# A change to a kernel

A Trainium2 kernel in Tile. Each change is traced through the code before it is run; then its result is given, and at the end why.

## The inputs

From the reference program:

~~~python
D_MODEL = 1024
BATCH = 1
SEQ = 1024
DEPTH = 2
GRID_W = 64
CTX_LEN = 256
N_HEADS_A = 4
DH_A = 64
DV_A = 2 * DH_A
WIDTH_A = N_HEADS_A * DV_A
N_HEADS_B = 4
DK_B = 64
DV_B = 64
WIDTH_BK = N_HEADS_B * DK_B
WIDTH_B = N_HEADS_B * DV_B
FN_GROUPS = 4
FN_GROUP_DIM = 64
WIDTH_C = FN_GROUPS * FN_GROUP_DIM
MIX_WIDTH = WIDTH_A + WIDTH_B + WIDTH_C
PROJ_SIZES = (WIDTH_A, WIDTH_A, WIDTH_A, WIDTH_BK, WIDTH_BK, WIDTH_BK, WIDTH_B, WIDTH_B, WIDTH_C)
PROJ_WIDTH = 3 * WIDTH_A + 3 * WIDTH_BK + 2 * WIDTH_B + WIDTH_C
D_FF = 2816
CONV_W = 3
Q_BLOCK = 128
CHUNK = 64
ROPE_BASE = 10000.0
EPS = 1e-6
kernel_name = 'hybrid_diffattn_hgrn2_fnet_convffn_dit'
_drawn_inputs = setup_inputs
def setup_inputs(seed: int = 0) -> dict:
    key = jax.random.key(seed)
    ks = jax.random.split(key, 20)
    f32 = jnp.float32
    def nrm(k, shape, s):
        return s * jax.random.normal(k, shape, f32)
    return {
        'x': nrm(ks[0], (BATCH, SEQ, D_MODEL), 1.0),
        'c': nrm(ks[1], (BATCH, D_MODEL), 1.0),
        'ctx': nrm(ks[2], (BATCH, CTX_LEN, D_MODEL), 1.0),
        'c_ctx': nrm(ks[3], (D_MODEL,), 1.0),
        'w_ada': nrm(ks[4], (DEPTH, D_MODEL, 6 * D_MODEL), 0.5 * D_MODEL ** -0.5),
        'b_ada': nrm(ks[5], (DEPTH, 6 * D_MODEL), 0.02),
        'norm1_w': 1.0 + nrm(ks[6], (DEPTH, D_MODEL), 0.05),
        'norm2_w': 1.0 + nrm(ks[7], (DEPTH, D_MODEL), 0.05),
        'w_in': nrm(ks[8], (DEPTH, D_MODEL, PROJ_WIDTH), D_MODEL ** -0.5),
        'lam_qk': nrm(ks[9], (DEPTH, 4, DH_A), 0.1),
        'subln_w': 1.0 + nrm(ks[10], (DEPTH, DV_A), 0.05),
        'lb_param': nrm(ks[11], (DEPTH, 2, WIDTH_BK), 0.5),
        'hgrn_norm_w': 1.0 + nrm(ks[12], (DEPTH, DV_B), 0.05),
        'w_fnet': nrm(ks[13], (DEPTH, WIDTH_C, WIDTH_C), WIDTH_C ** -0.5),
        'w_out': nrm(ks[14], (DEPTH, MIX_WIDTH, D_MODEL), MIX_WIDTH ** -0.5),
        'w_up': nrm(ks[15], (DEPTH, D_MODEL, 2 * D_FF), D_MODEL ** -0.5),
        'conv_w': jnp.array([0.0, 1.0, 0.0], f32)[None, :, None] + nrm(ks[16], (DEPTH, CONV_W, 2 * D_FF), 0.2),
        'conv_b': nrm(ks[17], (DEPTH, 2 * D_FF), 0.02),
        'w_down': nrm(ks[18], (DEPTH, D_FF, D_MODEL), D_FF ** -0.5),
        'final_norm_w': 1.0 + nrm(ks[19], (D_MODEL,), 0.05),
    }
def setup_inputs(seed=0):
    import zlib
    import numpy as np
    out = dict(_drawn_inputs(seed))
    spreads = {}
    factors = {'norm1_w': 2.907,
     'lam_qk': 8.0,
     'subln_w': 4.249,
     'hgrn_norm_w': 8.0,
     'conv_b': 6.539,
     'norm2_w': 4.65}
    for name, (base, spread) in spreads.items():
        noise = np.random.default_rng([zlib.crc32(name.encode()), seed]).standard_normal(out[name].shape)
        drawn = base * np.exp(spread * noise) if base else spread * noise
        out[name] = __import__('jax').numpy.asarray(drawn.astype(out[name].dtype))
    for name, factor in factors.items():
        out[name] = (out[name] * factor).astype(out[name].dtype)
    return out
~~~

## The kernel

This version passes the check below. Parts that the changes do not touch are left out, as marked.

~~~python
import math
from contextlib import ExitStack
import concourse.bass as bass
import concourse.tile as tile
from concourse import mybir
from concourse._compat import with_exitstack
F32 = mybir.dt.float32
BF16 = mybir.dt.bfloat16
F32R = mybir.dt.float32r
AF = mybir.ActivationFunctionType
ALU = mybir.AluOpType
AX = mybir.AxisListType
PSUM = bass.MemoryType.PSUM
P = 128
D = 1024
KD = D // P
CTX = 256
LAT = 1024
T = CTX + LAT
DEPTH = 2
NH = 4
DH = 64
CH = 64
NLEV = 7
SG = 256
EB, AHEAD, PC = 2, 1, 1
DFF = 2816
NF = DFF // P
EPS = 1e-6
LAT_CH = [(256, 512), (768, 512)]
CTX_CH = [(0, 256)]
SM = {}
_n = 0
for _l in range(DEPTH):
    for _name, _w in (("b_ada", 48), ("n1", 8), ("n2", 8), ("cw", 132), ("cb", 44), ("sub", 1), ("hg", 1), ("lb", 4)):
        SM[_name, _l] = _n
        _n += _w
SM["fin"] = _n
SM["c"] = _n + 8
NSM = _n + 24
CST = {}
# ... lines 42 to 45 left out
NCST = _n
ROPE_ORDER = [*range(0, 16), *range(32, 48), *range(16, 32), *range(48, 64)]
W_TILES = [*range(8), *range(12, 18), *range(20, 24)]
WT = {n: i for i, n in enumerate(W_TILES)}
def segs(chunks):
    return [(t0 + a, SG) for t0, n in chunks for a in range(0, n, SG)]
def cap(t, off, *dims):
    a = t[:, :] if len(t.shape) == 2 else t
    return bass.AP(a.tensor, a.offset + off, [list(a.ap[0])] + [list(d) for d in dims])
@with_exitstack
def backbone(ctx: ExitStack, tc: tile.TileContext, xt, cvec, wada, wada0, win, winv, wout, wup, wdown, wfn,
             small, lam4, cst, rope, dft, chm, out, dbg=None):
    nc = tc.nc
    V, S, G, PE, DMA = nc.vector, nc.scalar, nc.gpsimd, nc.tensor, nc.sync
    cp = ctx.enter_context(tc.tile_pool(name="const", bufs=1))
    wp = ctx.enter_context(tc.tile_pool(name="w", bufs=3))
    dp = ctx.enter_context(tc.tile_pool(name="dram", bufs=1, space=bass.MemoryType.DRAM))
    cs = cp.tile([P, NCST], F32, name="cs")
    sm = cp.tile([P, NSM], F32, name="sm")
    DMA.dma_start(out=sm, in_=small)
    DMA.dma_start(out=cs, in_=cst)
    def C(name):
        o, w = CST[name]
        return cs[:, o:o + w]
    ident, ones, bdiag = C("id"), C("ones"), C("bd")
    eps_t = cp.tile([P, 1], F32, name="eps_t")
    V.memset(eps_t, EPS)
    one_t = cp.tile([P, 1], F32, name="one_t")
    V.memset(one_t, 1.0)
    vd = [dp.tile([3, T, 256], F32, name=f"vd{l}") for l in range(DEPTH)]
    pj = [dp.tile([NH, 2, P, T], F32, name=f"pj{l}") for l in range(DEPTH)]
    ud = [dp.tile([2, P, T], F32, name=f"ud{l}") for l in range(DEPTH)]
    mgd = [dp.tile([8, P, T], F32, name=f"mgd{l}") for l in range(DEPTH)]
    xsd = dp.tile([KD, P, T], F32, name="xsd")
    csd = dp.tile([2, D], F32, name="csd")
    mod = [[cp.tile([P, 48], F32, name=f"mod{l}_{s}") for s in range(2)] for l in range(DEPTH)]
    scl = [[cp.tile([P, 16], F32, name=f"scl{l}_{s}") for s in range(2)] for l in range(DEPTH)]
    nlam = cp.tile([P, DEPTH], F32, name="nlam")
    subw = cp.tile([P, DEPTH], F32, name="subw")
    lbt = cp.tile([P, 3, 4], F32, name="lbt")
    def mark(label):
        if dbg is not None:
            dbg(label)
    def modcol(l, s, part, k):
        return mod[l][s][:, part * 8 + k: part * 8 + k + 1]
    def load_w(src, n=1024):
        raw = wp.tile([P, 1024], F32, tag="wr", bufs=2, name="wr")
        DMA.dma_start(out=raw[:, :n], in_=src)
        hi = wp.tile([P, 1024], F32R, tag="wh", name="wh")
        S.copy(out=hi[:, :n], in_=raw[:, :n])
        lo = wp.tile([P, 1024], F32R, tag="wl", bufs=2, name="wl")
        G.tensor_tensor(out=lo[:, :n], in0=raw[:, :n], in1=hi[:, :n], op=ALU.subtract)
        return hi, lo
    def terms3(kw):
        first, second = [], []
        for w, c, h in kw:
            first += [(w[0][:, c:c + P], h[0]), (w[0][:, c:c + P], h[1])]
            second.append((w[1][:, c:c + P], h[0]))
        return first + second
    def ada_tiles(pool, l, s, tiles, cb, eng_of, bufs=2):
        for n in tiles:
            raw = pool.tile([P, D], F32, tag="adaw", bufs=bufs, name="adaw")
            DMA.dma_start(out=raw, in_=wada[l, n])
            for si in s:
                acc = mod[l][si][:, n:n + 1]
                junk = pool.tile([P, D], F32, tag="adaj", bufs=1, name="adaj")
                if eng_of() is V:
                    V.scalar_tensor_tensor(out=junk, in0=raw, scalar=1.0, in1=cb[si], op0=ALU.mult, op1=ALU.mult, accum_out=acc)
                else:
                    G.tensor_tensor(out=junk, in0=raw, in1=cb[si], op=ALU.mult)
                    S.activation(out=junk, in_=junk, func=AF.Copy, accum_out=acc)
    def ada_start(pool, psp):
        row = pool.tile([2, D], F32, tag="crow", bufs=1, name="crow")
        DMA.dma_start(out=row, in_=cvec)
        S.activation(out=row, in_=row, func=AF.Silu)
        DMA.dma_start(out=csd, in_=row)
        ct = pool.tile([P, KD, 2], F32, tag="ct", bufs=1, name="ct")
        silu = S.activation(out=ct, in_=sm[:, SM["c"]:SM["c"] + 16].rearrange("p (k s) -> p k s", s=2), func=AF.Silu)
        with tc.issue_after(silu.ins):
            S.preload_act_table_set("natural_log_exp_and_others")
        for i in range(8):
            n0 = (i // 2) * 2 + (i % 2) * 8
            w = pool.tile([P, KD, 256], F32, tag="adaw", bufs=3, name="adaw")
            DMA.dma_start(out=w, in_=wada0[i])
            ps = psp.tile([2, 256], F32, tag="ada", bufs=2, name="adap")
            for k in range(KD):
                PE.matmul(ps, lhsT=ct[:, k, :], rhs=w[:, k, :], start=(k == 0), stop=(k == KD - 1))
            r = pool.tile([2, 256], F32, tag="adar", bufs=2, name="adar")
            S.copy(out=r, in_=ps)
            tp = psp.tile([P, 2, 2], F32, tag="adat", bufs=2, name="adat")
            for j in range(2):
                PE.transpose(tp[:, j, :], r[:, j * P:(j + 1) * P], ident[0:2, 0:2])
            o = SM["b_ada", 0] + n0
            for s in range(2):
                V.tensor_tensor(out=mod[0][s][:, n0:n0 + 2], in0=tp[:, :, s], in1=sm[:, o:o + 2], op=ALU.add)
                if i % 2:
                    mod_scale(0, s, 0, n0 - 8, n0 - 6)
    def ada_quarters(pool, l, s, tiles):
        part = pool.tile([P, len(s), 4, len(tiles)], F32, tag=f"part{len(s)}{len(tiles)}", bufs=1, name="part")
        for q in range(4):
            cb = []
            for si in s:
                t = pool.tile([P, 256], F32, tag=f"cq{si}", bufs=1, name="cq")
                DMA.dma_start(out=t, in_=csd[si, q * 256:(q + 1) * 256].partition_broadcast(P))
                cb.append(t)
            for i, n in enumerate(tiles):
                raw = pool.tile([P, 256], F32, tag="adaq", bufs=2, name="adaq")
                DMA.dma_start(out=raw, in_=wada[l, n, :, q * 256:(q + 1) * 256])
                for si in s:
                    junk = pool.tile([P, 256], BF16, tag="adaj", bufs=1, name="adaj")
                    V.scalar_tensor_tensor(out=junk, in0=raw, scalar=1.0, in1=cb[si], op0=ALU.mult, op1=ALU.mult,
                                           accum_out=part[:, si, q, i:i + 1])
                yield
        n0, n1 = tiles[0], tiles[-1] + 1
        for si in s:
            m = mod[l][si][:, n0:n1]
            V.tensor_tensor(out=m, in0=part[:, si, 0], in1=part[:, si, 1], op=ALU.add)
            for q in (2, 3):
                V.tensor_tensor(out=m, in0=m, in1=part[:, si, q], op=ALU.add)
            mod_bias(l, si, n0, n1)
    def load_c(pool, n):
        cb = []
        for s in range(n):
            t = pool.tile([P, D], F32, tag=f"cb{s}", bufs=1, name="cb")
            DMA.dma_start(out=t, in_=csd[s].partition_broadcast(P))
            cb.append(t)
        return cb
    def mod_bias(l, s, n0, n1):
        o = SM["b_ada", l]
        V.tensor_tensor(out=mod[l][s][:, n0:n1], in0=mod[l][s][:, n0:n1], in1=sm[:, o + n0:o + n1], op=ALU.add)
    def mod_scale(l, s, which, k0=0, k1=KD):
        o = SM["n1" if which == 0 else "n2", l]
        part = 1 if which == 0 else 4
        V.scalar_tensor_tensor(out=scl[l][s][:, which * 8 + k0:which * 8 + k1], in0=mod[l][s][:, part * 8 + k0:part * 8 + k1],
                               scalar=1.0, in1=sm[:, o + k0:o + k1], op0=ALU.add, op1=ALU.mult)
    def ranges(with_ctx):
        return [(256, 1024, 0)] + ([(0, 256, 1)] if with_ctx else [])
    class Rstd:
        def __init__(self, with_ctx, acc, tmp):
            self.lo = 0 if with_ctx else CTX
            self.with_ctx, self.acc, self.tmp, self.n = with_ctx, acc, tmp, 0
        def add(self, x, chunks=None):
            r = slice(self.lo, T)
            if self.n == 0:
                S.activation(out=self.acc[:, r], in_=x[:, r], func=AF.Square)
            else:
                sq = self.tmp()
                S.activation(out=sq[:, r], in_=x[:, r], func=AF.Square)
                V.tensor_tensor(out=self.acc[:, r], in0=self.acc[:, r], in1=sq[:, r], op=ALU.add)
            self.n += 1
        def finish(self, psp, tags=("gl", "gc"), nbuf=(3, 2)):
            acc = self.acc
            pl = psp.tile([P, 1024], F32, tag=tags[0], bufs=nbuf[0], name="ssl")
            for i, (t0, n) in enumerate(LAT_CH):
                PE.matmul(pl[:, i * 512:i * 512 + n], lhsT=ones, rhs=acc[:, t0:t0 + n], start=True, stop=True)
            if self.with_ctx:
                pc = psp.tile([P, 256], F32, tag=tags[1], bufs=nbuf[1], name="ssc")
                PE.matmul(pc, lhsT=ones, rhs=acc[:, 0:256], start=True, stop=True)
            for t0, n, s in ranges(self.with_ctx):
                S.activation(out=acc[:, t0:t0 + n], in_=(pl if s == 0 else pc), func=AF.Ln, scale=1.0 / D, bias=eps_t)
                S.activation(out=acc[:, t0:t0 + n], in_=acc[:, t0:t0 + n], func=AF.Exp, scale=-0.5)
            return acc
    def modulated(xs, rs, l, which, with_ctx, tmp, hp):
        lo = 0 if with_ctx else CTX
        hs = []
        for k in range(KD):
            t = tmp()
            hh = hp.tile([P, T], F32R, tag=f"hh{k}", name="hh")
            hl = hp.tile([P, T], F32R, tag=f"hl{k}", name="hl")
            for t0, n, s in ranges(with_ctx):
                r = slice(t0, t0 + n)
                bias = modcol(l, s, 0 if which == 0 else 3, k)
                V.scalar_tensor_tensor(out=t[:, r], in0=xs[k][:, r], scalar=scl[l][s][:, which * 8 + k:which * 8 + k + 1], in1=rs[:, r],
                                       op0=ALU.mult, op1=ALU.mult)
                if k % 2 == 0:
# ... lines 221 to 224 left out
            if k % 2:
                S.copy(out=hh[:, lo:], in_=t[:, lo:])
                G.tensor_tensor(out=hl[:, lo:], in0=t[:, lo:], in1=hh[:, lo:], op=ALU.subtract)
            hs.append((hh, hl))
        return hs
    def mixers(l, hs, hpool, xsrc, ada):
        last = l == DEPTH - 1
        lo = 256 if last else 0
        both = LAT_CH + CTX_CH
        qch = LAT_CH if last else both
        epool = tc.tile_pool(name=f"stage{l}", bufs=2, side="right")
        ep = epool.__enter__()
        with tc.tile_pool(name=f"psg{l}", bufs=3, space=PSUM) as psg:
            def gemm(nt, chunks, evac):
                w = load_w(win[l, nt])
                for t0, n in chunks:
                    ps = psg.tile([P, 512], F32, tag="g", name="g")
                    for i, (a, b) in enumerate(terms3([(w, k * P, hs[k]) for k in range(KD)])):
                        PE.matmul(ps[:, :n], lhsT=a, rhs=b[:, t0:t0 + n], start=(i == 0), stop=(i == 3 * KD - 1))
                    evac(ps[:, :n], t0, n)
            def gemm_v(j):
                ws = [load_w(winv[l, j, i]) for i in range(2)]
                terms = []
                for i, w in enumerate(ws):
                    for k in range(4):
                        for wi, hi in ((0, 0), (0, 1), (1, 0)):
                            terms.append((wi, hs[i * 4 + k][hi], w[wi][:, k * 256:(k + 1) * 256]))
                terms.sort(key=lambda x: x[0])
                for i in range(T // P):
                    ps = psg.tile([P, 512], F32, tag="g", name="gv")
                    for m, (_, a, b) in enumerate(terms):
                        PE.matmul(ps[:, :256], lhsT=a[:, i * P:(i + 1) * P], rhs=b, start=(m == 0), stop=(m == len(terms) - 1))
                    st = ep.tile([P, 512], F32, tag="st", name="st")
                    S.copy(out=st[:, :256], in_=ps[:, :256])
                    DMA.dma_start(out=vd[l][j, i * P:(i + 1) * P, :], in_=st[:, :256])
            def spill(dst):
                def f(ps, t0, n):
                    st = ep.tile([P, 512], F32, tag="st", name="st")
                    S.copy(out=st[:, :n], in_=ps)
                    DMA.dma_start(out=dst[:, t0:t0 + n], in_=st[:, :n])
                return f
            def head(h):
                gemm(4 + h, both, spill(pj[l][h, 0]))
                gemm(h, qch, spill(pj[l][h, 1]))
            with tc.tile_pool(name=f"psx{l}", bufs=5, space=PSUM) as psx:
                with tc.tile_pool(name=f"hgrn{l}", bufs=1, side="right") as gp:
# ... lines 271 to 282 left out
                zpools = [tc.tile_pool(name=f"za{l}", bufs=1, side="right")]
                zps = [zpools[0].__enter__()]
                rpool = tc.tile_pool(name=f"rope{l}", bufs=2, side="right")
                rpp = rpool.__enter__()
                zls = {}
                def ztiles(i):
                    zl = zps[i].tile([P, 2, T], F32R, tag="zl", name="zl")
                    V.memset(zl[64:128, 0, :].bitcast(F32), 0.0)
                    V.memset(zl[0:64, 1, :].bitcast(F32), 0.0)
                    zls[i] = zl
                rows = (slice(0, 64), slice(64, 128))
                def late(h):
                    zk = zps[h % 2].tile([P, 2, T], F32R, tag="zk", name="zk")
                    zq = zps[h % 2].tile([P, 2, T], F32R, tag="zq", name="zq")
                    zl = zls[h % 2]
                    for isq in range(2):
                        for t0, n in (qch if isq else CTX_CH + LAT_CH):
                            cs_ = slice(t0, t0 + n)
                            raw = rpp.tile([P, 512], F32, tag="raw", bufs=1, name="raw")
                            DMA.dma_start(out=raw[:, :n], in_=pj[l][h, isq, :, cs_])
                            if t0 >= CTX:
                                rp = rpp.tile([P, 2, 512], F32, tag="rp", bufs=1, name="rp")
                                DMA.dma_start(out=rp, in_=rope[:, :, t0 - CTX:t0 - CTX + n])
                                rot = rpp.tile([P, 512], F32, tag="rot", bufs=1, name="rot")
                                for b in range(4):
                                    DMA.dma_start(out=rot[b * 32:b * 32 + 32, :], in_=pj[l][h, isq, (b ^ 1) * 32:(b ^ 1) * 32 + 32, cs_])
                                V.tensor_tensor(out=raw, in0=raw, in1=rp[:, 0, :], op=ALU.mult)
                                G.tensor_tensor(out=rot, in0=rot, in1=rp[:, 1, :], op=ALU.mult)
                                V.tensor_tensor(out=raw, in0=raw, in1=rot, op=ALU.add)
                            hi = rpp.tile([P, 512], F32R, tag="hi", bufs=1, name="hi")
                            lw = rpp.tile([P, 512], F32R, tag="lw", bufs=1, name="lw")
                            scale = DH ** -0.5 if isq else 1.0
                            S.activation(out=hi[:, :n], in_=raw[:, :n], func=AF.Copy, scale=scale)
                            V.scalar_tensor_tensor(out=lw[:, :n], in0=raw[:, :n], scalar=scale, in1=hi[:, :n], op0=ALU.mult, op1=ALU.subtract)
                            for c in range(2):
                                r, ro = rows[c], rows[1 - c]
                                to = [(zq, r, hi), (zq, ro, hi), (zl, r, lw)] if isq else [(zk, r, hi), (zk, ro, lw)]
                                for z, rr, part in to:
                                    DMA.dma_start(out=z[rr, c, cs_].bitcast(F32), in_=part[r, :n].bitcast(F32))
                    return zk, zq, zl
                mark("fnet")
                with tc.tile_pool(name=f"fnet{l}", bufs=1, side="right") as fp:
                    fnet(l, fp, psx, not last)
                    mark("fill2")
                    ztiles(0)
                    zs = [late(0)]
                    head(3)
                    gemm_v(1)
                hpool.__exit__(None, None, None)
        zpools.append(tc.tile_pool(name=f"zb{l}", bufs=1, side="right"))
        zps.append(zpools[1].__enter__())
        ztiles(1)
        MA = (4, 5, 6)
        with tc.tile_pool(name=f"mga{l}", bufs=len(MA), side="left") as mga:
            with tc.tile_pool(name=f"att{l}", bufs=2, side="left") as ap, tc.tile_pool(name=f"psa{l}", bufs=2, space=PSUM) as pst:
                mark("att")
                attention(l, ap, zs, lambda h: zs.append(late(h)), pst)
                mark("mga")
                ms = load_merge(l, MA, mga, last)
            zpools[1].__exit__(None, None, None)
            rpool.__exit__(None, None, None)
            zpools[0].__exit__(None, None, None)
            epool.__exit__(None, None, None)
            xpool = tc.tile_pool(name=f"x{l + 1}", bufs=1, side="right")
            xp = xpool.__enter__()
            xs = [xp.tile([P, T], F32, tag=f"x{k}", name="xs") for k in range(KD)]
            mark("wout")
            MB = (7, 0, 1, 2, 3)
            npool = tc.tile_pool(name=f"ns{l}", bufs=1, side="right")
            np_ = npool.__enter__()
            norm = Rstd(not last, np_.tile([P, T], F32, tag="acc", name="acc"), lambda: np_.tile([P, T], F32, tag="sq", bufs=2, name="sq"))
            with tc.tile_pool(name=f"mgb{l}", bufs=len(MB), side="left") as mgb, tc.tile_pool(name=f"psw{l}", bufs=8, space=PSUM) as psg:
                with tc.tile_pool(name=f"ada{l}", bufs=1, side="left") as pre:
                    mark("ada")
                    ada(pre)
                    mark("wout")
                    ms += load_merge(l, MB, mgb, last)
                    wout_all(l, xs, ms, psg, xsrc, last, norm)
        return xs, xpool, norm, npool
    def load_merge(l, ks, mgp, last):
        ms = []
        for k in ks:
            mh = mgp.tile([P, T], F32R, tag="mh", name="mh")
            ml = mgp.tile([P, T], F32R, tag="ml", name="ml")
            for t0, n in LAT_CH + ([] if last else CTX_CH):
                raw = mgp.tile([P, 512], F32, tag="mraw", bufs=2, name="mraw")
                DMA.dma_start(out=raw[:, :n], in_=mgd[l][k, :, t0:t0 + n])
                S.copy(out=mh[:, t0:t0 + n], in_=raw[:, :n])
                G.tensor_tensor(out=ml[:, t0:t0 + n], in0=raw[:, :n], in1=mh[:, t0:t0 + n], op=ALU.subtract)
            ms.append((k, (mh, ml)))
        return ms
    def wout_all(l, xs, ms, psg, xsrc, last, norm):
        lo = 256 if last else 0
        for d in range(KD):
            DMA.dma_start(out=xs[d][:, lo:], in_=xsrc[d][:, lo:])
            w = load_w(wout[l, d])
            for t0, n in LAT_CH + ([] if last else CTX_CH):
                ps = psg.tile([P, 512], F32, tag="g", name="g")
                for i, (a, b) in enumerate(terms3([(w, k * P, m) for k, m in ms])):
                    PE.matmul(ps[:, :n], lhsT=a, rhs=b[:, t0:t0 + n], start=(i == 0), stop=(i == 3 * KD - 1))
                V.scalar_tensor_tensor(out=xs[d][:, t0:t0 + n], in0=ps[:, :n], scalar=modcol(l, 0 if t0 else 1, 2, d), in1=xs[d][:, t0:t0 + n],
                                       op0=ALU.mult, op1=ALU.add)
            norm.add(xs[d])
    def logsig(gp, ps, n, want_m):
        w = gp.tile([P, 512], F32, tag="w", bufs=2, name="w")
        S.activation(out=w[:, :n], in_=ps, func=AF.Abs)
        S.activation(out=w[:, :n], in_=w[:, :n], func=AF.Exp, scale=-1.0)
        S.activation(out=w[:, :n], in_=w[:, :n], func=AF.Ln, bias=one_t)
        g = gp.tile([P, 512], F32, tag="g", bufs=2, name="g")
        V.scalar_tensor_tensor(out=g[:, :n], in0=ps, scalar=0.0, in1=w[:, :n], op0=ALU.min, op1=ALU.subtract)
        if want_m:
            V.scalar_tensor_tensor(out=w[:, :n], in0=ps, scalar=0.0, in1=w[:, :n], op0=ALU.max, op1=ALU.add)
        return g, w
    def hgrn_pair(l, p, gp, psx, gemm, gemm_v, both, qch):
        last = l == DEPTH - 1
        NCK = T // CH
        kk = gp.tile([P, 2, T], F32, tag="kk", name="kk")
        uw = gp.tile([P, 2, T], F32, tag="uw", name="uw")
        tb = gp.tile([P, 2, NCK], F32, tag="tb", name="tb")
        q = gp.tile([P, T], F32, tag="q", name="q")
        vt = gp.tile([P, T // P, P], F32, tag="vt", name="vt")
        ds = gp.tile([P, 2, NCK, CH], F32, tag="ds", name="ds")
# ... lines 405 to 425 left out
        def qev(ps, t0, n):
            S.copy(out=q[:, t0:t0 + n], in_=ps)
        def gev(ps, t0, n):
            g, _ = logsig(gp, ps, n, False)
            S.activation(out=g[:, :n], in_=g[:, :n], func=AF.Exp)
            V.tensor_tensor(out=g[:, :n], in0=ps, in1=g[:, :n], op=ALU.mult)
            DMA.dma_start(out=mgd[l][4 + p, :, t0:t0 + n], in_=g[:, :n])
# ... lines 433 to 440 left out
        for t0, n in segs(both):
            g0, ng = t0 // P, n // P
            kt = gp.tile([P, 2, SG], F32, tag="A", bufs=2, name="kt")
# ... lines 444 to 450 left out
            for g in range(0, ng, 2):
                tp = psx.tile([P, 2, 2, P], F32, tag="x", name="tp")
# ... lines 453 to 455 left out
                ts = gp.tile([P, 2, 2, P], F32, tag="kts", bufs=2, name="kts")
                S.copy(out=ts, in_=tp)
                kts.append(ts)
            dps = [psx.tile([P, 4, 2, CH], F32, tag="x", name="dps") for _ in range(2)]
# ... lines 460 to 469 left out
        dec = gp.tile([P, 2, NCK], F32, tag="dec", name="dec")
        S.activation(out=dec, in_=tb, func=AF.Exp)
# ... lines 472 to 477 left out
        before = [{orders[d][i]: orders[d][i - 1] for i in range(1, NCK)} for d in range(2)]
        qp = gp.tile([P, 2, 2, SG], F32, tag="qp", name="qp")
        V.memset(qp[0:64, :, 1, :], 0.0)
        V.memset(qp[64:128, :, 0, :], 0.0)
        for t0, n in segs(qch):
            g0, ng, c0, nk = t0 // P, n // P, t0 // CH, n // CH
            e2 = gp.tile([P, 2, SG], F32, tag="A", bufs=2, name="e2")
# ... lines 485 to 495 left out
            for lev in range(NLEV):
                A = gp.tile([P, SG], F32, tag=f"LA{lev}", bufs=1, name="LA")
                if lev < NLEV - 1:
                    m = 1 << lev
                    nb = n // (2 * m)
                    B = gp.tile([P, SG], F32, tag=f"LB{lev}", bufs=1, name="LB")
                    E = gp.tile([P, 2, SG], F32, tag="E", bufs=2, name="E")
# ... lines 503 to 518 left out
            for g in range(ng):
                for h in range(2):
                    sp = psx.tile([P, NLEV, CH], F32, tag="x", name="sp")
# ... lines 522 to 526 left out
                    mk = gp.tile([P, NLEV, CH], F32, tag="mk", bufs=2, name="mk")
                    V.tensor_tensor(out=mk, in0=sp, in1=C("mask").rearrange("p (l t) -> p l t", t=CH), op=ALU.mult)
                    sc = gp.tile([P, CH], F32, tag="sc", bufs=4, name="sc")
                    V.tensor_reduce(out=sc, in_=mk.rearrange("p l t -> p t l"), axis=AX.X, op=ALU.add)
                    scs[g, h] = sc
            o = gp.tile([P, SG], F32, tag="o", bufs=1, name="o")
            for g in range(ng):
                for j in range(2):
                    c = c0 + 2 * g + j
                    ops = psx.tile([P, CH], F32, tag="x", name="ops")
# ... lines 537 to 546 left out
            sq = gp.tile([P, SG], F32, tag="sq", bufs=1, name="sq")
            S.activation(out=sq[:, :n], in_=o[:, :n], func=AF.Square)
            ss = psx.tile([P, 512], F32, tag="x", name="ss")
# ... lines 550 to 553 left out
            gt = gp.tile([P, SG], F32, tag="gt", bufs=1, name="gt")
            DMA.dma_start(out=gt[:, :n], in_=mgd[l][4 + p, :, t0:t0 + n])
            V.scalar_tensor_tensor(out=o[:, :n], in0=o[:, :n], scalar=sm[:, hw:hw + 1], in1=gt[:, :n], op0=ALU.mult, op1=ALU.mult)
            rec = gp.tile([P, SG], F32, tag="rec", bufs=1, name="rec")
            V.tensor_tensor(out=rec[:, :n], in0=o[:, :n], in1=sq[:, :n], op=ALU.mult)
            DMA.dma_start(out=mgd[l][4 + p, :, t0:t0 + n], in_=rec[:, :n])
    def fnet(l, fp, psx, with_ctx):
        wf = fp.tile([P, 2, 256], F32, name="wf")
        DMA.dma_start(out=wf, in_=wfn[l])
        cm = fp.tile([P, 2, 2, P], F32, name="cm")
        DMA.dma_start(out=cm, in_=chm)
        alt = fp.tile([P, 512], F32, name="alt")
        DMA.dma_start(out=alt, in_=dft[2, 0, :, 0, :])
        for t0, L, s in ranges(with_ctx):
            H = L // 2
            nl = H // P
            dm = fp.tile([P, 2, 4, 512], F32, tag="dm", name="dm")
# ... lines 571 to 574 left out
            for i in range(2):
                u = fp.tile([P, 1024], F32, tag="u", name="u")
                DMA.dma_start(out=u[:, :L], in_=ud[l][i, :, t0:t0 + L])
                ue = fp.tile([P, 512], F32, tag="ue", bufs=2, name="ue")
                uo = fp.tile([P, 512], F32, tag="uo", name="uo")
# ... lines 580 to 584 left out
                ve = fp.tile([P, 4, 2, P], F32, tag="ve", name="ve")
                for lt in range(0, nl, 2):
                    n2 = min(2, nl - lt)
                    vp = psx.tile([P, 2, 2, P], F32, tag="x", name="vp")
# ... lines 589 to 593 left out
                u2 = fp.tile([P, 2], F32, tag="u2", bufs=2, name="u2")
                V.tensor_copy(out=u2[:, 0:1], in_=u[:, H:H + 1])
                junk = fp.tile([P, 512], F32, tag="ue", bufs=2, name="junk")
                V.scalar_tensor_tensor(out=junk[:, :H], in0=ue[:, :H], scalar=1.0, in1=alt[:, :H], op0=ALU.mult, op1=ALU.mult,
                                       accum_out=u2[:, 1:2])
                V.tensor_tensor(out=u2[:, 1:2], in0=u2[:, 1:2], in1=u2[:, 0:1], op=ALU.add)
                sp = psx.tile([P, 2], F32, tag="x", name="sp2")
                PE.matmul(sp, lhsT=cm[:, s, 0, :], rhs=u2, start=True, stop=True)
                s2 = fp.tile([P, 2], F32, tag="s2", bufs=2, name="s2")
                V.tensor_copy(out=s2, in_=sp)
                pq = [psx.tile([P, 512], F32, tag="x", name="pq") for _ in range(2)]
# ... lines 605 to 607 left out
                pt = fp.tile([P, 512], F32, tag="ue", bufs=2, name="pt")
                V.scalar_tensor_tensor(out=pt[:, :H], in0=alt[:, :H], scalar=s2[:, 0:1], in1=pq[0][:, :H], op0=ALU.mult, op1=ALU.add)
                y = fp.tile([P, 1024], F32, tag="y", bufs=2, name="y")
# ... lines 611 to 614 left out
            for nt in range(2):
                for c0 in range(0, L, 512):
                    n = min(512, L)
                    fps = psx.tile([P, 512], F32, tag="x", name="fps")
                    for i in range(2):
                        PE.matmul(fps[:, :n], lhsT=wf[:, i, nt * P:(nt + 1) * P], rhs=ys[i][:, c0:c0 + n], start=(i == 0), stop=(i == 1))
                    fo = fp.tile([P, 512], F32, tag="ue", bufs=2, name="fo")
                    S.copy(out=fo[:, :n], in_=fps[:, :n])
                    DMA.dma_start(out=mgd[l][6 + nt, :, t0 + c0:t0 + c0 + n], in_=fo[:, :n])
    def attention(l, ap, zs, more, pst):
        last = l == DEPTH - 1
        q0 = 256 if last else 0
        def prep(h):
            if len(zs) == h:
                more(h)
            zk, zq, zl = zs[h]
            vt = ap.tile([P, T // P, P], F32, tag="vt", name="vt")
            DMA.dma_start(out=vt, in_=vd[l][h // 2, :, h % 2 * P:(h % 2 + 1) * P].rearrange("(g p) v -> p g v", p=P))
            oh = ap.tile([P, 10, P], F32, tag="oh", name="oh")
            st = ap.tile([P, 4, 10], F32, tag="st", name="st")
            heads[h] = {"zk": zk, "zq": zq, "zl": zl, "vt": vt, "oh": oh, "st": st}
        def post(h):
# ... lines 637 to 643 left out
            for b0 in range(a, b, 4):
                nb = min(4, b - b0)
                tp = pst.tile([P, 512], F32, tag="t", name="tp")
                for j in range(nb):
                    PE.transpose(tp[:, j * P:(j + 1) * P], oh[:, b0 + j, :], ident)
                mo = ap.tile([P, 512], F32, tag="mo", name="mo")
                S.activation(out=mo[:, :nb * P], in_=tp[:, :nb * P], func=AF.Copy, scale=subw[:, l:l + 1])
                DMA.dma_start(out=mgd[l][h, :, b0 * P:(b0 + nb) * P], in_=mo[:, :nb * P])
        def scores(h, qt):
# ... lines 653 to 657 left out
            mx = ap.tile([P, 6], F32, tag="mx", bufs=4, name="mx")
            for c in range(2):
                sp = pst.tile([P, 1536], F32, tag="s", name="sp")
# ... lines 661 to 666 left out
                e = ap.tile([P, T], F32, tag=f"e{c}", bufs=EB, name="e")
                S.activation(out=e[:, :nk], in_=sv, func=AF.Exp, bias=mx[:, c:c + 1], accum_out=st[:, c, qt:qt + 1])
                es_.append(e)
            return nk, mx, es_
        def values(h, qt, nk, mx, es_):
# ... lines 672 to 675 left out
            if qt % 3 == PC:
                G.tensor_scalar(out=es_[1][:, :nk], in0=es_[1][:, :nk], scalar1=mx[:, 2:3], scalar2=None, op0=ALU.mult)
                G.tensor_tensor(out=es_[0][:, :nk], in0=es_[0][:, :nk], in1=es_[1][:, :nk], op=ALU.add)
            else:
                V.scalar_tensor_tensor(out=es_[0][:, :nk], in0=es_[1][:, :nk], scalar=mx[:, 2:3], in1=es_[0][:, :nk], op0=ALU.mult, op1=ALU.add)
            at = ap.tile([P, 10, P], F32, tag="at", name="at")
            for b in range(0, nk // P, 4):
                nb = min(4, nk // P - b)
                tp = pst.tile([P, 512], F32, tag="t", name="tp")
# ... lines 685 to 687 left out
            op = pst.tile([P, P], F32, tag="t", name="op")
# ... lines 689 to 691 left out
            jk = ap.tile([P, P], F32, tag="jk", name="jk")
            S.activation(out=jk, in_=op, func=AF.Square, accum_out=st[:, 2, qt:qt + 1])
        heads = {}
        qts = list(range(q0 // P, 10))
# ... lines 696 to 698 left out
        def finish():
            h, qt, a = pend.pop(0)
            values(h, qt, *a)
            if qt == qts[-1]:
                post(h)
# ... lines 704 to 713 left out
    def gemm_t(psp, terms, with_ctx, evac):
        pl = psp.tile([P, 1024], F32, tag="gl", bufs=3, name="gl")
        nt = len(terms)
        for i, (t0, n) in enumerate(LAT_CH):
            for j, (a, b) in enumerate(terms):
                PE.matmul(pl[:, i * 512:i * 512 + n], lhsT=a, rhs=b[:, t0:t0 + n], start=(j == 0), stop=(j == nt - 1))
        pc = None
        if with_ctx:
            pc = psp.tile([P, 256], F32, tag="gc", bufs=2, name="gc")
            for j, (a, b) in enumerate(terms):
                PE.matmul(pc, lhsT=a, rhs=b[:, 0:256], start=(j == 0), stop=(j == nt - 1))
        evac(pl, 256, 1024, 0)
        if with_ctx:
            evac(pc, 0, 256, 1)
    def phase_c(l, xs, hs, psp, fp, norm, rest, PART=2):
        last = l == DEPTH - 1
        lo = 256 if last else 0
        if True:
            cw, cb = SM["cw", l], SM["cb", l]
            def conv(nt):
                w = load_w(wup[l, nt])
                terms = terms3([(w, k * P, hs[k]) for k in range(KD)])
                cv = fp.tile([P, T], F32, tag="cv", bufs=3, name="cv")
                def tap(j):
                    return sm[:, cw + nt * 3 + j:cw + nt * 3 + j + 1]
                def ev(ps, t0, n, s):
                    S.activation(out=cv[:, t0:t0 + n], in_=ps, func=AF.Identity, scale=tap(1), bias=sm[:, cb + nt:cb + nt + 1])
                    V.scalar_tensor_tensor(out=cv[:, t0 + 1:t0 + n], in0=ps[:, 0:n - 1], scalar=tap(0), in1=cv[:, t0 + 1:t0 + n], op0=ALU.mult, op1=ALU.add)
                    V.scalar_tensor_tensor(out=cv[:, t0:t0 + n - 1], in0=ps[:, 1:n], scalar=tap(2), in1=cv[:, t0:t0 + n - 1], op0=ALU.mult, op1=ALU.add)
                gemm_t(psp, terms, not last, ev)
                return cv
            def up(f):
                g = conv(f)
                silu = S.activation(out=g[:, lo:], in_=g[:, lo:], func=AF.Silu)
                if f == NF - 1:
                    with tc.issue_after(silu.ins):
                        S.preload_act_table_set("natural_log_exp_and_others")
                v = conv(NF + f)
                V.tensor_tensor(out=v[:, lo:], in0=g[:, lo:], in1=v[:, lo:], op=ALU.mult)
                ah = fp.tile([P, T], F32R, tag="ah", bufs=PART + 1, name="ah")
                al = fp.tile([P, T], F32R, tag="al", bufs=PART + 1, name="al")
                S.copy(out=ah[:, lo:], in_=v[:, lo:])
                V.tensor_tensor(out=al[:, lo:], in0=v[:, lo:], in1=ah[:, lo:], op=ALU.subtract)
                return ah, al
            def down(fs, end=False):
                ws = [(load_w(wdown[l, f]), a) for f, a in fs]
                for d in range(KD):
                    terms = terms3([(w, d * P, act) for w, act in ws])
                    def ev(ps, t0, n, s, d=d):
                        V.scalar_tensor_tensor(out=xs[d][:, t0:t0 + n], in0=ps, scalar=modcol(l, s, 5, d), in1=xs[d][:, t0:t0 + n],
                                               op0=ALU.mult, op1=ALU.add)
                    gemm_t(psp, terms, not last, ev)
                    if end:
                        norm.add(xs[d])
            todo = []
            for f in range(NF):
                todo.append((f, up(f)))
                for _ in range(32 if f < 1 else 10):
                    next(rest, None)
                if len(todo) == PART + 1:
                    down(todo[:PART])
                    todo = todo[PART:]
            down(todo, True)
    turn = [0]
    def eng():
        turn[0] += 1
        return G if turn[0] % 3 == 1 else V
    xpool = tc.tile_pool(name="x0", bufs=1, side="right")
    xp = xpool.__enter__()
    xs = [xp.tile([P, T], F32, tag=f"x{k}", name="xs") for k in range(KD)]
    prepool = tc.tile_pool(name="pre0", bufs=1, side="right")
    pre = prepool.__enter__()
    pspool = tc.tile_pool(name="ps0", bufs=1, space=PSUM)
    ps0 = pspool.__enter__()
    n1 = tc.tile_pool(name="n1", bufs=1, side="right")
    np_ = n1.__enter__()
    hpool = tc.tile_pool(name="h0", bufs=1, side="left")
    hp = hpool.__enter__()
    mark("norm1_0")
    def ntmp():
        return np_.tile([P, T], F32, tag="t", bufs=2, name="t")
    norm = Rstd(True, np_.tile([P, T], F32, tag="acc", name="acc"), ntmp)
    for k in range(KD):
        DMA.dma_start(out=xs[k], in_=xt[k])
        norm.add(xs[k])
    rs = norm.finish(ps0, nbuf=(1, 1))
    mark("ada_first")
    ada_start(pre, ps0)
    mark("mod1_0")
    hs = modulated(xs, rs, 0, 0, True, ntmp, hp)
    if True:
        lq = pre.tile([P, DEPTH, 4, DH], F32, tag="lq", name="lq")
        DMA.dma_start(out=lq, in_=lam4)
        lt = pre.tile([P, DEPTH, 2, DH], F32, tag="lt", name="lt")
        V.tensor_tensor(out=lt, in0=lq[:, :, 0:4:2, :], in1=lq[:, :, 1:4:2, :], op=ALU.mult)
        ls = pre.tile([P, DEPTH, 2], F32, tag="ls", name="ls")
        V.tensor_reduce(out=ls, in_=lt, axis=AX.X, op=ALU.add)
        S.activation(out=ls, in_=ls, func=AF.Exp)
        for l in range(DEPTH):
            li = 0.8 - 0.6 * math.exp(-0.3 * l)
            V.tensor_tensor(out=nlam[:, l:l + 1], in0=ls[:, l, 1:2], in1=ls[:, l, 0:1], op=ALU.subtract)
            V.tensor_scalar(out=nlam[:, l:l + 1], in0=nlam[:, l:l + 1], scalar1=-li, scalar2=None, op0=ALU.add)
            V.tensor_scalar(out=subw[:, l:l + 1], in0=sm[:, SM["sub", l]:SM["sub", l] + 1], scalar1=1.0 - li, scalar2=None, op0=ALU.mult)
        x0, x1 = (sm[:, SM["lb", i]:SM["lb", i] + 4] for i in range(2))
        lw = pre.tile([P, 3, 4], F32, tag="lw", name="lw")
        V.tensor_tensor(out=lw[:, 0, :], in0=x0, in1=x1, op=ALU.max)
        V.tensor_tensor(out=lw[:, 1, :], in0=x0, in1=lw[:, 0, :], op=ALU.subtract)
        V.tensor_tensor(out=lw[:, 2, :], in0=x1, in1=lw[:, 0, :], op=ALU.subtract)
        lx = pre.tile([P, 3, 4], F32, tag="lx", name="lx")
        S.activation(out=lx[:, 1:3, :], in_=lw[:, 1:3, :], func=AF.Exp)
        V.tensor_tensor(out=lx[:, 0, :], in0=lx[:, 1, :], in1=lx[:, 2, :], op=ALU.add)
        S.activation(out=lx[:, 0, :], in_=lx[:, 0, :], func=AF.Ln)
        V.tensor_tensor(out=lbt[:, 0, :], in0=lw[:, 2, :], in1=lx[:, 0, :], op=ALU.subtract)
        V.tensor_tensor(out=lbt[:, 1, :], in0=lw[:, 1, :], in1=lx[:, 0, :], op=ALU.subtract)
        V.tensor_tensor(out=lbt[:, 2, :], in0=x0, in1=x1, op=ALU.subtract)
    for p_ in (n1, pspool, prepool, xpool):
        p_.__exit__(None, None, None)
    def ada0(pre):
        cb = load_c(pre, 2)
        for n0, n1 in ((16, 24), (24, 40)):
            ada_tiles(pre, 0, (0, 1), range(n0, n1), cb, eng)
            for s in range(2):
                mod_bias(0, s, n0, n1)
        for s in range(2):
            mod_scale(0, s, 1)
    def ada_rest(pool):
        yield from ada_quarters(pool, 0, (0, 1), range(40, 48))
        yield from ada_quarters(pool, 1, (0, 1), range(0, 16))
        for s in range(2):
            mod_scale(1, s, 0)
        yield from ada_quarters(pool, 1, (0,), range(16, 48))
        mod_scale(1, 0, 1)
    for l in range(DEPTH):
        last = l == DEPTH - 1
        src = [xt[k] for k in range(KD)] if l == 0 else [xsd[k] for k in range(KD)]
        xs, xpool, norm, npool = mixers(l, hs, hpool, src, ada0 if l == 0 else lambda pre: None)
        pspool = tc.tile_pool(name=f"psbc{l}", bufs=1, space=PSUM)
        psp = pspool.__enter__()
        h2pool = tc.tile_pool(name=f"h2{l}", bufs=1, side="left")
        hp = h2pool.__enter__()
        mark(f"norm2_{l}")
        with tc.tile_pool(name=f"n2{l}", bufs=2, side="right") as n2:
            rs = norm.finish(psp)
            hs = modulated(xs, rs, l, 1, not last, lambda: n2.tile([P, T], F32, tag="t", name="t"), hp)
        npool.__exit__(None, None, None)
        mark(f"ffn_{l}")
        fpool = tc.tile_pool(name=f"ffn{l}", bufs=2, side="right")
        fp = fpool.__enter__()
        def ftmp():
            return fp.tile([P, T], F32, tag="cv", bufs=3, name="t")
        norm = Rstd(not last, fp.tile([P, T], F32R, tag="ah", bufs=3, name="acc").bitcast(F32), ftmp)
        rpool = tc.tile_pool(name=f"rest{l}", bufs=1, side="right")
        phase_c(l, xs, hs, psp, fp, norm, iter(()) if last else ada_rest(rpool.__enter__()))
        if not last:
            rpool.__exit__(None, None, None)
        rs = norm.finish(psp)
        h2pool.__exit__(None, None, None)
        if not last:
            mark("norm1_1")
            for k in range(KD):
                DMA.dma_start(out=xsd[k][:, CTX:], in_=xs[k][:, CTX:])
            hpool = tc.tile_pool(name=f"h{l + 1}", bufs=1, side="left")
            hs = modulated(xs, rs, l + 1, 0, True, ftmp, hpool.__enter__())
        else:
            mark("final")
            for k in range(KD):
                o = ftmp()
                V.scalar_tensor_tensor(out=o[:, CTX:], in0=xs[k][:, CTX:], scalar=sm[:, SM["fin"] + k:SM["fin"] + k + 1], in1=rs[:, CTX:],
                                       op0=ALU.mult, op1=ALU.mult)
                DMA.dma_start(out=out[k], in_=o[:, CTX:])
        for p_ in (fpool, pspool, xpool):
            p_.__exit__(None, None, None)
def _constants(np):
    f32 = np.float32
    cst = np.zeros((P, NCST), f32)
    def put(name, a):
        o, w = CST[name]
        cst[:, o:o + w] = a
# ... lines 892 to 898 left out
    for lev in range(NLEV - 1):
        m = 1 << lev
        mk[:, lev] = (s[:, None] // (2 * m) == t[None] // (2 * m)) & (s[:, None] // m != t[None] // m)
    mk[:, NLEV - 1] = s[:, None] == t[None]
    put("mask", mk.reshape(P, -1))
    put("rst", (np.arange(512) % CH != 0)[None])
    half = DH // 2
    inv = (10000.0 ** (-np.arange(0, half, 2, dtype=np.float64) / half)).astype(f32)
    pos_r = np.repeat(np.arange(LAT // 64), 64).astype(f32)
    pos_c = np.tile(np.arange(64), LAT // 64).astype(f32)
    ar, ac = pos_r[:, None] * inv, pos_c[:, None] * inv
    ang = np.concatenate([ar, ar, ac, ac], axis=-1).astype(np.float64)
    sgn = np.where(np.arange(DH) % 32 < 16, -1.0, 1.0)
# ... lines 912 to 915 left out
    for si, L in enumerate((LAT, CTX)):
        H = L // 2
        ij = (np.arange(H)[:, None] * np.arange(H)[None]) % L
        for a, f in enumerate((np.cos, np.sin)):
            m = f(2 * np.pi * ij / L)
            dft[a, si, :, :H // P, :H] = m.reshape(H // P, P, H).transpose(1, 0, 2)
    dft[2, 0, :, 0:2, :] = np.where(np.arange(1024) % 2 == 0, 1.0, -1.0).reshape(1, 2, 512)
    ij = (np.arange(64)[:, None] * np.arange(64)[None]) % 64
    chm = np.zeros((P, 2, 2, P), f32)
    for si, L in enumerate((LAT, CTX)):
        for a, f in enumerate((np.cos, np.sin)):
            chm[:, si, a] = np.kron(np.eye(2), f(2 * np.pi * ij / 64)) / math.sqrt(64 * L)
    return cst, rope, dft, chm
def _layout(np, i):
    A = np.ascontiguousarray
    i = {k: np.asarray(v) for k, v in i.items()}
    def wt(w):
        l, k, n = w.shape
        return A(w.reshape(l, k // P, P, n // P, P).transpose(0, 3, 2, 1, 4)).reshape(l, n // P, P, k)
    def cols(v):
        return v.reshape(-1, P).T
    xt = np.concatenate([i["ctx"][0], i["x"][0]], axis=0).T.reshape(KD, P, T)
    small = np.zeros((P, NSM), np.float32)
    for l in range(DEPTH):
        def put(name, a):
            small[:, SM[name, l]:SM[name, l] + a.shape[1]] = a
        put("b_ada", cols(i["b_ada"][l]))
        put("n1", cols(i["norm1_w"][l]))
        put("n2", cols(i["norm2_w"][l]))
        put("cw", i["conv_w"][l].reshape(3, 44, P).transpose(2, 1, 0).reshape(P, 132))
        put("cb", cols(i["conv_b"][l]))
        put("sub", i["subln_w"][l].reshape(P, 1))
        put("hg", np.concatenate([i["hgrn_norm_w"][l]] * 2).reshape(P, 1))
# ... lines 949 to 952 left out
    qk = np.arange(i["w_in"].shape[2])
    qk[:1024] = (np.arange(16)[:, None] * DH + np.array(ROPE_ORDER)[None]).reshape(-1)
    return {
        "xt": A(xt),
# ... lines 957 to 966 left out
        "small": small,
        "lam4": A(np.broadcast_to(i["lam_qk"][None], (P, DEPTH, 4, DH))),
        "cst": cst, "rope": rope, "dft": dft, "chm": chm,
    }
def kernel(**inputs):
    import numpy as _np
    import concourse.bacc as _bacc
    import concourse.tile as _tile
    from concourse import mybir as _mybir
    from concourse.bass_utils import run_bass_kernel_spmd as _run
    nc = _bacc.Bacc("TRN2", target_bir_lowering=False, num_devices=1)
    arrays = _layout(_np, inputs)
    args = {k: nc.dram_tensor(k, a.shape, _mybir.dt.from_np(a.dtype), kind="ExternalInput").ap() for k, a in arrays.items()}
    args["out"] = nc.dram_tensor("out", (KD, P, LAT), _mybir.dt.float32, kind="ExternalOutput").ap()
    with _tile.TileContext(nc, schedule_with_timeline_sim=True) as tc:
        backbone(tc, **args)
    r = _run(nc, [arrays], core_ids=[0])
# ... lines 984 to 986 left out
~~~

## The check

Each version is built for the chip and then run in the instruction-level simulator with its race detector on. The run must end, and the outputs must be finite and agree with the reference within bounds. A version can fail by a data race, a semaphore race, a deadlock, NaN or inf, wrong values, a read of memory that it has not written, or a refusal by the build. The simulator fills memory that was never written with NaN and refuses most reads of bytes that still belong to an earlier tile. Tile gives a tile its slot at its first write; tiles of one tag take their slots in the order in which the code first writes them, while other ready work may be reordered; a deadlock over slots is found when the kernel is built. The race detector takes semaphore waits and drains, with what follows from them, as order. Queue order serves between TensorE's matmuls and transposes, except in the row-tile case below; on another engine it does not order a compute instruction's write after an earlier compute instruction's read, whatever the distance. It also counts as data races, when nothing orders them, two engines on one PSUM bank and 32-partition quadrant, reads included; two matmuls from different row tiles of one tiling mode into one bank and quadrant; and two Pool instructions in which different Q7 cores both read or both write the same 16 partitions, the cores being counted from each operand's start partition. A wait on an engine's compute instruction covers its earlier compute instructions. Most reads of SBUF or PSUM bytes last written under another tensor's name are refused, padding included.

## Change 1, to the kernel above

~~~diff
--- before.py
+++ after.py
@@ -117,11 +117,11 @@
     def ada_start(pool, psp):
         row = pool.tile([2, D], F32, tag="crow", bufs=1, name="crow")
         DMA.dma_start(out=row, in_=cvec)
-        S.activation(out=row, in_=row, func=AF.Silu)
+        silu0 = S.activation(out=row, in_=row, func=AF.Silu)
         DMA.dma_start(out=csd, in_=row)
         ct = pool.tile([P, KD, 2], F32, tag="ct", bufs=1, name="ct")
         silu = S.activation(out=ct, in_=sm[:, SM["c"]:SM["c"] + 16].rearrange("p (k s) -> p k s", s=2), func=AF.Silu)
-        with tc.issue_after(silu.ins):
+        with tc.issue_after(silu0.ins), tc.issue_after(silu.ins):
             S.preload_act_table_set("natural_log_exp_and_others")
         for i in range(8):
             n0 = (i // 2) * 2 + (i % 2) * 8
@@ -151,11 +151,12 @@
             for i, n in enumerate(tiles):
                 raw = pool.tile([P, 256], F32, tag="adaq", bufs=2, name="adaq")
                 DMA.dma_start(out=raw, in_=wada[l, n, :, q * 256:(q + 1) * 256])
+                after = yield
                 for si in s:
                     junk = pool.tile([P, 256], BF16, tag="adaj", bufs=1, name="adaj")
-                    V.scalar_tensor_tensor(out=junk, in0=raw, scalar=1.0, in1=cb[si], op0=ALU.mult, op1=ALU.mult,
-                                           accum_out=part[:, si, q, i:i + 1])
-                yield
+                    with tc.issue_after(after):
+                        V.scalar_tensor_tensor(out=junk, in0=raw, scalar=1.0, in1=cb[si], op0=ALU.mult, op1=ALU.mult,
+                                               accum_out=part[:, si, q, i:i + 1])
         n0, n1 = tiles[0], tiles[-1] + 1
         for si in s:
             m = mod[l][si][:, n0:n1]
@@ -730,17 +731,26 @@
         lo = 256 if last else 0
         if True:
             cw, cb = SM["cw", l], SM["cb", l]
+            next(rest, None)
+            def fill(after, n):
+                for _ in range(n):
+                    try:
+                        rest.send(after.ins)
+                    except StopIteration:
+                        pass
             def conv(nt):
                 w = load_w(wup[l, nt])
                 terms = terms3([(w, k * P, hs[k]) for k in range(KD)])
                 cv = fp.tile([P, T], F32, tag="cv", bufs=3, name="cv")
+                last_ = [None]
                 def tap(j):
                     return sm[:, cw + nt * 3 + j:cw + nt * 3 + j + 1]
                 def ev(ps, t0, n, s):
                     S.activation(out=cv[:, t0:t0 + n], in_=ps, func=AF.Identity, scale=tap(1), bias=sm[:, cb + nt:cb + nt + 1])
                     V.scalar_tensor_tensor(out=cv[:, t0 + 1:t0 + n], in0=ps[:, 0:n - 1], scalar=tap(0), in1=cv[:, t0 + 1:t0 + n], op0=ALU.mult, op1=ALU.add)
-                    V.scalar_tensor_tensor(out=cv[:, t0:t0 + n - 1], in0=ps[:, 1:n], scalar=tap(2), in1=cv[:, t0:t0 + n - 1], op0=ALU.mult, op1=ALU.add)
+                    last_[0] = V.scalar_tensor_tensor(out=cv[:, t0:t0 + n - 1], in0=ps[:, 1:n], scalar=tap(2), in1=cv[:, t0:t0 + n - 1], op0=ALU.mult, op1=ALU.add)
                 gemm_t(psp, terms, not last, ev)
+                fill(last_[0], 2)
                 return cv
             def up(f):
                 g = conv(f)
@@ -760,16 +770,16 @@
                 for d in range(KD):
                     terms = terms3([(w, d * P, act) for w, act in ws])
                     def ev(ps, t0, n, s, d=d):
-                        V.scalar_tensor_tensor(out=xs[d][:, t0:t0 + n], in0=ps, scalar=modcol(l, s, 5, d), in1=xs[d][:, t0:t0 + n],
-                                               op0=ALU.mult, op1=ALU.add)
+                        last_[0] = V.scalar_tensor_tensor(out=xs[d][:, t0:t0 + n], in0=ps, scalar=modcol(l, s, 5, d), in1=xs[d][:, t0:t0 + n],
+                                                          op0=ALU.mult, op1=ALU.add)
+                    last_ = [None]
                     gemm_t(psp, terms, not last, ev)
+                    fill(last_[0], 1 + d % 2)
                     if end:
                         norm.add(xs[d])
             todo = []
             for f in range(NF):
                 todo.append((f, up(f)))
-                for _ in range(32 if f < 1 else 10):
-                    next(rest, None)
                 if len(todo) == PART + 1:
                     down(todo[:PART])
                     todo = todo[PART:]
@@ -830,14 +840,13 @@
         p_.__exit__(None, None, None)
     def ada0(pre):
         cb = load_c(pre, 2)
-        for n0, n1 in ((16, 24), (24, 40)):
+        for n0, n1 in ((16, 24), (24, 40), (40, 48)):
             ada_tiles(pre, 0, (0, 1), range(n0, n1), cb, eng)
             for s in range(2):
                 mod_bias(0, s, n0, n1)
         for s in range(2):
             mod_scale(0, s, 1)
     def ada_rest(pool):
-        yield from ada_quarters(pool, 0, (0, 1), range(40, 48))
         yield from ada_quarters(pool, 1, (0, 1), range(0, 16))
         for s in range(2):
             mod_scale(1, s, 0)
@@ -863,7 +872,7 @@
             return fp.tile([P, T], F32, tag="cv", bufs=3, name="t")
         norm = Rstd(not last, fp.tile([P, T], F32R, tag="ah", bufs=3, name="acc").bitcast(F32), ftmp)
         rpool = tc.tile_pool(name=f"rest{l}", bufs=1, side="right")
-        phase_c(l, xs, hs, psp, fp, norm, iter(()) if last else ada_rest(rpool.__enter__()))
+        phase_c(l, xs, hs, psp, fp, norm, (x for x in ()) if last else ada_rest(rpool.__enter__()))
         if not last:
             rpool.__exit__(None, None, None)
         rs = norm.finish(psp)
~~~

### Trace

1. The diff, hunk by hunk.
 - a) `ada_start`: the first Silu's handle is kept as `silu0`, and the table preload sits under two `issue_after` blocks. Only ScalarE order is touched.
 - b) `ada_quarters`: the `yield` moves between the `adaq` DMA and the multiplies. It now receives `after`, and each `V.scalar_tensor_tensor` gets an order edge to it. Tags `adaq`, `adaj`, `cq*` and `part*` are concerned.
 - c) `phase_c`, `conv`: a priming `next(rest, None)`, a helper `fill`, `last_` in `conv`, and `fill(last_[0], 2)`.
 - d) `down`: `last_` is set by `ev`, then `fill(last_[0], 1 + d % 2)`; the old 32/10 pump is removed.
 - e) `ada0` gains (40, 48); `ada_rest` loses `range(40, 48)` of layer 0.
 - f) `iter(())` becomes a generator expression.

2. Hunk a. Can the two edges make a cycle? `silu0` and `silu` are both traced on ScalarE before the preload, so both edges run from the preload back to earlier instructions. `silu0` waits for the `cvec` DMA and `silu` for the `sm` DMA, and neither needs the preload. The later Ln/Exp work uses the set that is preloaded. No memory operand changes, so the edges only narrow the schedule.

3. Hunk b, Python protocol. Is a non-None value ever sent to an unstarted generator? `next(rest, None)` runs once at the top of `phase_c`. In layer 0 it enters `ada_rest`, then `ada_quarters(1, (0, 1), 0..15)`, issues the `cq0` and `cq1` DMAs and the DMA of tile 0 into `adaq`, and stops at `after = yield`. The first `rest.send(after.ins)` therefore resumes a started generator, and `yield from` passes the value inward.
 When the 64th send ends the first sub-generator, the second starts and is advanced to its own first yield within that same send. So its first `after` also comes from a send, and `after` is never None at `tc.issue_after(after)`. No yield lies inside the `with`, so no block remains open across the caller's instructions.

4. Layer 1: `(x for x in ())` has `send`. The priming `next` exhausts it, and a send to a finished generator raises StopIteration, which `fill` catches. The former `iter(())` had no `send`; hunk f supplies it.

5. Are there enough sends? Yields in `ada_rest`: 4 quarters × 16 tiles = 64, then 4 × 32 = 128, in all 192. With the wait before the compute, 192 sends after priming are needed to run the last multiply, the sums, `mod_bias` and `mod_scale(1, 0, 1)`.
 Supplied: 44 convs × 2 = 88. `down` runs at f = 2, 4, ..., 20 (10 times) and once at the end, 11 calls; each has four even d (1) and four odd d (2), 12 sends, so 132. Total 220, which exceeds 192. Before the final `down` there are 88 + 120 = 208, so the generator finishes before it. The remaining 28 sends or so only raise StopIteration. Thus `mod[1]` and `scl[1]` are complete before `rpool.__exit__` and before `modulated(xs, rs, l + 1, ...)`.

6. Are all bytes of `part` written before the sums? For (0, 1) the indices are si 0..1, q 0..3, i 0..15, one accumulator column each: 2·4·16 = 128 columns, all covered by 64 sends with two multiplies each. For (0,) there are 4·32 = 128 columns. The sums are traced after the last resumption of that sub-generator. Closed by the loop nest.

7. `mod[1]` columns used later: both streams for 0..15 (shift, scale of norm1); stream 0 only for 16..47. Layer 1 is last, with `qch` and wout over LAT only (`0 if t0 else 1` gives 0 as t0 is 256 or 768), and `ranges(False)` gives s = 0. No unwritten column is read by the printed lines.

8. Hunk e. Who now writes `mod[0][s][:, 40:48]`, which `modcol(l, s, 5, d)` reads in `down`? `ada_tiles(pre, 0, (0, 1), range(40, 48), ...)` writes each column by `accum_out=acc`, on VectorE directly or by GpSimd multiply then ScalarE Copy. Then `mod_bias(0, s, 40, 48)` adds the bias. All is traced inside `mixers(0)`, before `phase_c`, with dependencies on the same `mod` tile. `cb` is loaded over the full D, so each column is the full 1024-long dot product. `wada[0, n]` for 40..47 was already indexed by the former quarters call, so it is in range. The loop's `n1` is local to `ada0`. The operands are all SBUF, so the GpSimd form is legal; no PSUM is involved.

9. The parity of `eng` over 16 more calls: `turn` cycles by 3 and both branches give the same value up to rounding. The shared `adaj` (one slot) and `adaw` (two) are first written in code order, and tracked releases cover the engine change.

10. Slots in the rest pool: can the new edges deadlock? First trip: DMA of tile 0, conv 0, then multiply 0 after conv 0's last tap, DMA of tile 1, multiply 1 after the same tap, DMA of tile 2. Tile 2 takes tile 0's `adaq` slot, freed by multiply 0. That multiply waits for conv 0's tap, which needs `load_w(wup[0, 0])`, traced before.
 Middle trip, at a quarter's end (send 16): multiply 15 of q = 0, then the `cq0` and `cq1` DMAs of q = 1 reuse single slots released by multiply 15, then the next `adaq` DMA, then a yield. Every order edge and every release points to earlier code.
 Does the tap ever need a later multiply? It needs PSUM `gl`/`gc`, a `cv` slot, `hs` and weights; none depends on a rest-pool tile. In `down`, `ev` needs `mod[0]`, finished in step 8, and no longer anything from the rest pool. No cycle results.

11. `last_` in `down` is assigned after `def ev` but before `gemm_t` calls `ev`, so the closure finds a list. In layer 0 `evac` runs twice, and the last entry is the context one. In layer 1 it is the latent one. It is never None at `fill`, whose `after.ins` uses the same attribute as `silu.ins`, on a VectorE handle. `issue_after` acts on `ins`'s engine, VectorE, which matches the multiply.

12. Could the order edge stand in for a needed wait? The tap writes `cv` or `xs`; the multiply reads `raw` and `cb` and writes `junk` and `part`. They share no bytes, so a NoSync edge suffices. The RAW from DMA to `raw` and the WAW on `junk` remain tracked by tile access. The Trainium skill's vector page says the pipeline flush does not make a same-engine read after write safe. The sums that read `part` just after its accumulator writes are tracked dependencies and receive semaphores.

13. Space: the rest pool loses tag `part28` and gains none; the `ada` pool's tags are unchanged. Neighbours: the multiply's two SBUF inputs both start at partition 0, so the quadrant hazard of that page does not arise.

14. Forecast. The riskiest new access is the read of `modcol(0, s, 5, d)` in `down`, closed by `ada0`'s third range with its `mod_bias`. Next is generator completion, closed by 220 sends against 192. No race, cycle or unwritten read was found. What remains uncertain is whether the builder accepts nested `issue_after` blocks. The version should pass.

Verdict before the run: it passes the check (chance of passing: 90 in 100).

### Result

The version passed the check.

## Why change 1 passed

A near version read memory that it had not written, or went out of bounds:

~~~text
RuntimeError: Attempt to read data for sbuf tensor mod1_0_83 (id: 12) accessed memory that's uninitialized
~~~

From that version to this one:

~~~diff
--- before.py
+++ after.py
@@ -775,5 +775,5 @@
                     last_ = [None]
                     gemm_t(psp, terms, not last, ev)
-                    fill(last_[0], 1)
+                    fill(last_[0], 1 + d % 2)
                     if end:
                         norm.add(xs[d])
~~~

The easiest place to break was the count of sends. With the loop `for _ in range(32 if f < 1 else 10)` gone, `ada_rest` advances, after the priming `next(rest, None)`, only through `fill`. Its yields are 4·16 + 4·32 = 192. After the priming `next(rest, None)`, the 192nd send is the one that runs the last multiply, the sums into `mod[1][0][:, 16:48]`, `mod_bias` and `mod_scale(1, 0, 1)`.

The 44 calls of `conv` give 88 sends. The 11 calls of `down`, with `fill(last_[0], 1 + d % 2)` over eight values of `d`, give 11·12 = 132. The total of 220 exceeds 192, and 208 have been sent before the last `down`.

The near version has `fill(last_[0], 1)`, which gives 11·8 = 88, so 176 in all. That is 16 short. The second `ada_quarters` stops in its last quarter, before the lines after its loops, so columns 16 to 47 are never written. No Python error follows, because an unfinished generator is simply dropped.

The message names `mod1_0_83`, a read of uninitialized memory. The first reader in code order is likely `modcol(l, 0 if t0 else 1, 2, d)` in `wout_all` of layer 1, though the message does not name the instruction. The rule that a read needs an earlier write comes from the check and the message; the shortage comes from the code.

On a chip. No chip run of this version is shown, and a pass in the simulator leaves that open.

The trace in hindsight. The forecast was right. Step 5 decided it: 220 sends against 192, with completion before the last `down`; the recount gives the same numbers. Step 6 added that the sums come only after the last resumption, which is why a shortage leaves whole columns unwritten. Step 14 placed the read of `mod[0]` columns 40 to 47 above generator completion; the near version's run shows a break at completion. The pass settles the doubt left open there, that the builder accepts nested `issue_after` blocks, and the build found no slot deadlock from the new edges, as step 10 argued. No step rested on a left-out line.

To carry over. When work in a generator is advanced from new places, count its yields against the sends that the loops really make, and check that the code after the last yield runs before its results are read.
